# A change to a kernel

A Trainium2 kernel in raw Bass. Each change is traced through the code before it is run; then its result is given, and at the end why.

## The inputs

From the reference program:

~~~python
D_MODEL = 2048
BATCH = 1
SEQ = 256
DEPTH = 2
N_MIXERS = 4
N_REPEAT = max(DEPTH // N_MIXERS, 1)
BLK = 128
NEG = -1e30
EPS = 1e-6
F32 = jnp.float32
REL_BUCKETS = 32
REL_MAX_DIST = 2048
REL_HEADS = 32
MLA_HEADS = 16
MLA_Q_RANK = 512
MLA_KV_RANK = 512
MLA_NOPE = 128
MLA_ROPE = 64
MLA_V = 128
ROPE_THETA = 10000.0
SWA_Q_HEADS = 32
SWA_KV_HEADS = 4
SWA_HEAD_DIM = 64
SWA_WINDOW = 128
DIL_HEADS = 32
DIL_HEAD_DIM = 64
DIL_PAIRS = ((128, 1), (512, 4), (2048, 16))
FOX_HEADS = 16
FOX_HEAD_DIM = 128
D_FF = 5632
CONV_WIDTH = 3
kernel_name = 'hybrid_interleaved_mla_swa_dilated_fox'
_drawn_inputs = setup_inputs
def setup_inputs(seed: int = 0) -> dict:
    key = jax.random.key(seed)
    ks = iter(jax.random.split(key, 32))
    R, D = N_REPEAT, D_MODEL
    def w(shape, fan_in):
        return jax.random.normal(next(ks), shape, F32) * fan_in ** -0.5
    def gain(shape):
        return 1.0 + 0.02 * jax.random.normal(next(ks), shape, F32)
    def small(shape, scale):
        return scale * jax.random.normal(next(ks), shape, F32)
    x = jax.random.normal(next(ks), (BATCH, SEQ, D), F32)
    offset = jax.random.randint(next(ks), (BATCH, 1), 0, 1024, dtype=jnp.int32)
    positions = offset + jnp.arange(SEQ, dtype=jnp.int32)[None, :]
    swa_qkv = (SWA_Q_HEADS + 2 * SWA_KV_HEADS) * SWA_HEAD_DIM
    return {
        'x': x,
        'positions': positions,
        'rel_bias': small((REL_BUCKETS, REL_HEADS), 0.3),
        'norm_mix': gain((DEPTH, D)),
        'norm_ffn': gain((DEPTH, D)),
        'mla_w_in': w((R, D, MLA_Q_RANK + MLA_KV_RANK + MLA_ROPE), D),
        'mla_g_q': gain((R, MLA_Q_RANK)),
        'mla_g_kv': gain((R, MLA_KV_RANK)),
        'mla_w_qb': w((R, MLA_Q_RANK, MLA_HEADS * (MLA_NOPE + MLA_ROPE)), MLA_Q_RANK),
        'mla_w_kvb': w((R, MLA_KV_RANK, MLA_HEADS * (MLA_NOPE + MLA_V)), MLA_KV_RANK),
        'mla_w_o': w((R, MLA_HEADS * MLA_V, D), MLA_HEADS * MLA_V),
        'swa_w_qkv': w((R, D, swa_qkv), D),
        'swa_b_qkv': small((R, swa_qkv), 0.02),
        'swa_sinks': small((R, SWA_Q_HEADS), 0.5),
        'swa_w_o': w((R, SWA_Q_HEADS * SWA_HEAD_DIM, D), SWA_Q_HEADS * SWA_HEAD_DIM),
        'swa_b_o': small((R, D), 0.02),
        'dil_w_qkv': w((R, D, 3 * DIL_HEADS * DIL_HEAD_DIM), D),
        'dil_w_o': w((R, DIL_HEADS * DIL_HEAD_DIM, D), DIL_HEADS * DIL_HEAD_DIM),
        'fox_w_in': w((R, D, 3 * FOX_HEADS * FOX_HEAD_DIM + FOX_HEADS), D),
        'fox_b_f': 2.0 + small((R, FOX_HEADS), 0.5),
        'fox_w_o': w((R, FOX_HEADS * FOX_HEAD_DIM, D), FOX_HEADS * FOX_HEAD_DIM),
        'ffn_w_in': w((DEPTH, D, 2 * D_FF), D),
        'ffn_conv_w': w((DEPTH, CONV_WIDTH, 2 * D_FF), CONV_WIDTH),
        'ffn_conv_b': small((DEPTH, 2 * D_FF), 0.01),
        'ffn_w_out': w((DEPTH, D_FF, D), D_FF),
        'final_norm': gain((D,)),
    }
def setup_inputs(seed=0):
    import zlib
    import numpy as np
    out = dict(_drawn_inputs(seed))
    spreads = {}
    factors = {'norm_mix': 5.507,
     'norm_ffn': 2.704,
     'mla_g_q': 8.0,
     'mla_g_kv': 8.0,
     'swa_b_qkv': 3.205,
     'swa_sinks': 31.234,
     'swa_b_o': 24.264,
     'ffn_conv_b': 5.372,
     'final_norm': 7.424}
    for name, (base, spread) in spreads.items():
        noise = np.random.default_rng([zlib.crc32(name.encode()), seed]).standard_normal(out[name].shape)
        drawn = base * np.exp(spread * noise) if base else spread * noise
        out[name] = __import__('jax').numpy.asarray(drawn.astype(out[name].dtype))
    for name, factor in factors.items():
        out[name] = (out[name] * factor).astype(out[name].dtype)
    return out
~~~

## The kernel

This version passes the check below. Parts that the changes do not touch are left out, as marked.

~~~python
import math
from contextlib import ExitStack
import numpy as np
import concourse.bass as bass
from concourse import mybir
F32 = mybir.dt.float32
F32R = mybir.dt.float32r
I32 = mybir.dt.int32
ALU = mybir.AluOpType
ACT = mybir.ActivationFunctionType
P = 128
T = 256
D = 2048
KT = D // P
FF = 5632
FT = FF // P
RANK = 512
HEADS_A, NOPE, ROPE, VDIM = 16, 128, 64, 128
# ... lines 19 to 24 left out
SLOTS = 4
CH = 1024
EARLY = 2
AHEAD = 8
# ... lines 29 to 37 left out
PC_END = PC_CONVB + 2 * CT
class Phase:
    def __init__(self, chunk0, chunks, group0, groups):
        self.c0, self.n, self.g0, self.ng = chunk0, chunks, group0, groups
        self.c1, self.g1 = chunk0 + chunks, group0 + groups
def phases():
    out, c, g = {}, 0, 0
    for name, n, m in (("a_in", 18, 3), ("a_q", 16, 8), ("a_kv", 16, 8), ("a_out", 32, 4),
                       ("f0_in", 176, 22), ("f0_out", 88, 4), ("b_in", 40, 5), ("b_out", 32, 4),
                       ("f1_in", 176, 22), ("f1_out", 88, 4)):
        out[name] = Phase(c, n, g, m)
# ... lines 49 to 57 stand in the diff
    return scores, 4 - scores, 6 - scores
OUT_BANKS = [(4 * (PH["f1_out"].g1 % 2) + 2 * k) % 8 for k in range(4)]
class Lin:
    def __init__(self, c, k=0, i=None):
        self.c, self.k, self.i = c, k, i
    def __add__(self, d):
        return Lin(self.c + d, self.k, self.i)
    def __sub__(self, d):
        return self + (-d)
    def times(self, m):
        return Lin(self.c * m, self.k * m, self.i)
    def over(self, d):
        assert self.i is None or self.k % d == 0
        return Lin(self.c // d, self.k // d, self.i)
    def mod(self, d):
        assert self.i is None or self.k % d == 0
        return self.c % d
    @property
    def v(self):
        return self.c if self.i is None else self.i * self.k + self.c
# ... lines 78 to 83 left out
class Steps:
    def __init__(self, eng, sem):
        self.eng, self.sem, self.n, self.at = eng, sem, 0, None
# ... lines 87 to 90 left out
    def sync(self):
        self.eng.wait_ge(self.sem, Lin(self.n, *(self.at or ())).v)
    def loop(self, start, end, per, body):
        n0 = self.n
        def inner(i):
            self.n, self.at = n0 - start * per, (per, i)
            body(i)
            assert self.n == n0 - start * per + per, f"steps in the loop: {self.n - n0 + start * per}"
# ... lines 99 to 105 stand in the diff
    def region(nbytes):
        at = top[0]
        top[0] += (nbytes + 31) // 32 * 32
        assert top[0] <= nc.sbuf_usable_end, (top[0], nc.sbuf_usable_end)
        return at
    def place(name, shape, dt, at):
        return nc.alloc_sbuf_tensor_at(name, shape, dt, offset=at)
    def new(name, shape, dt=F32):
        return place(name, shape, dt, region(int(np.prod(shape[1:])) * 4))
    raw = [new(f"raw{s}", [P, CH]) for s in range(SLOTS)]
    w_hi = [new(f"w_hi{s}", [P, CH], F32R) for s in range(SLOTS)]
    w_lo = [new(f"w_lo{s}", [P, CH], F32R) for s in range(SLOTS)]
# ... lines 118 to 122 left out
    up = new("up", [P, 4, T + 2])
    par = new("par", [P, 7 * P])
    ident = new("ident", [P, P])
    ones = new("ones", [P, P])
    inv_rms = new("inv_rms", [P, T])
    rs_col = new("rs_col", [P, 6])
    sqa = new("sqa", [P, T])
    eps = new("eps", [P, 2])
# ... lines 131 to 140 left out
    yt = place("yt", [P, 2, D], F32, ra)
# ... lines 142 to 157 left out
    rg = region(FT * 2 * T * 4)
    r_o = rg + 57344
    op_ffn = place("op_ffn", [P, FT, 2, T], F32R, rg)
    op_att = place("op_att", [P, KT, 2, T], F32R, r_o)
    op_lat = place("op_lat", [P, 8, 2, T], F32R, r_o)
    onehot = place("onehot", [BUCKETS + 1, 384], F32, rg + 20480)
    relb = place("relb", [BUCKETS + 1, HEADS_B], F32, rg + 22016)
    q_nope = place("q_nope", [P, HEADS_A, T], F32, rg)
# ... lines 166 to 171 stand in the diff
    rsq = place("rsq", [P, T], F32, r_o + 18944)
    rsk = place("rsk", [P, T], F32, r_o + 19968)
    sqb = place("sqb", [P, T], F32, r_o + 20992)
    ang = place("ang", [P, T], F32, r_o + 22016)
    turn = place("turn", [P, T], F32, r_o + 23040)
    posi = place("posi", [P, T], I32, r_o + 24064)
    invf = place("invf", [P, 1], F32, r_o + 25088)
    q_win = place("q_win", [P, KT, T], F32, rg)
    win_bias = place("win_bias", [P, HEADS_B, T], F32, rg + 24576)
    v_win = cv[:, 2:4, :]
    bvrow = up[:, 0, 2:T + 2]
    ctx = ExitStack()
    with ctx:
# ... lines 185 to 191 stand in the diff
        rope_in = sem("rope_in")
        mask_in = sem("mask_in")
        bias_out = sem("bias_out")
        win_bias_in = sem("win_bias_in")
        sinks_in = sem("sinks_in")
        stored = sem("stored")
        const_set = sem("const_set")
        bias_row_product = sem("bias_row_product")
        brow_ready = sem("brow_ready")
        raw_full = [sem(f"raw_full{s}") for s in range(SLOTS)]
# ... lines 202 to 206 left out
        operand_in_cv = sem("operand_in_cv")
        operand_hi = sem("operand_hi")
        operand_lo = sem("operand_lo")
        squares_added = sem("squares_added")
        norm_sum = sem("norm_sum")
        norm_root_taken = sem("norm_root_taken")
# ... lines 213 to 242 left out
        outputs_lo = sem("outputs_lo")
        y_scaled = sem("y_scaled")
        last_squares = sem("last_squares")
        y_transposed = sem("y_transposed")
        y_act = sem("y_act")
        y_dve = sem("y_dve")
        block = ctx.enter_context(nc.Block())
# ... lines 250 to 278 stand in the diff
            rest = PH["a_kv"].c0
            repeat(sp, 0, (CHUNKS - rest) // SLOTS, lambda i: [load(Lin(rest + k, SLOTS, i)) for k in range(SLOTS)])
            for k in range(4):
                half, cols = k // 2, slice(k % 2 * (D // 2), (k % 2 + 1) * (D // 2))
                sp.wait_ge(y_act, k + 1)
                sp.wait_ge(y_dve, k + 1)
                sp.dma_start(out[half * P:(half + 1) * P, cols], yt[:, half, cols]).then_inc(stored, 16)
            sp.wait_ge(stored, 64)
            sp.wait_ge(bias_out, 16)
        @block.tensor
        def _(pe):
            mm = nc.tensor.matmul
            def feature_tile(bank, whi, wlo, op, start, stop, cols=T):
                def high():
                    return mm(ps[:, bank, 0:2 * T], whi, op, start=start, stop=stop)
                def low():
                    return mm(ps[:, bank, 0:T], wlo, op[:, 0, :], start=False, stop=False)
# ... lines 296 to 300 left out
            def w_chunk(n, op, kt0, first, last, b0, tiles=(0, 1, 2, 3)):
                s = n.mod(SLOTS)
# ... lines 303 to 309 left out
            def token_chunk(n, op, kt0, first, last, bank, wcols):
                s = n.mod(SLOTS)
                for half in range(2):
                    t0 = half * P
                    for k in range(2):
                        hi, lo = op[:, kt0 + k, 0, t0:t0 + P], op[:, kt0 + k, 1, t0:t0 + P]
                        o = ps[:, bank + half, 0:T]
                        mm(o, hi, wcols(w_hi[s], k), start=first and k == 0, stop=False)
                        mm(o, hi, wcols(w_lo[s], k), start=False, stop=False)
                        z = mm(o, lo, wcols(w_hi[s], k), start=False, stop=last and k == 1)
# ... lines 320 to 324 left out
            def sum_squares(norm, src, bank, cols=False):
                pe.wait_ge(squares_added, NORM_SQ[norm])
                z = mm(ps[:, bank, 0:T], ones[:, :], src[:, :], start=True, stop=True)
                if cols:
                    for half in range(2):
                        z = mm(ps[:, bank, T + half:T + half + 1], src[:, half * P:(half + 1) * P],
                               ones[:, 0:1], start=True, stop=True)
                z.then_inc(norm_sum, 1)
# ... lines 333 to 346 stand in the diff
            for c in range(2):
                n = Lin(ph.c0 + 16 + c)
                pe.wait_ge(lo_ready, (n + 1).v)
                for k in range(8):
                    w = slice(k * P, (k + 1) * P)
                    z = feature_tile(0, w_hi[n.mod(SLOTS)][:, w], w_lo[n.mod(SLOTS)][:, w],
                                     op_in[:, 8 * c + k, :, :], c == 0 and k == 0, c == 1 and k == 7)
# ... lines 354 to 356 left out
            pe.wait_ge(c_in, 16)
            mm(ps[0:HEADS_B, 6, 0:384], relb[:, :], onehot[:, :], start=True, stop=True).then_inc(bias_row_product, 1)
            ph = PH["a_q"]
            def rotate(r, bank, src):
                if r.i is not None or r.c >= 1:
                    pe.wait_ge(banks_free, (r + PH["a_q"].g0).v)
# ... lines 363 to 365 left out
                mm(ps[:, bank, 0:T], rot[:, :], src, start=True, stop=True).then_inc(rope_rotated, 1)
            def q_group(k):
                b0 = 3 * (k + 1).mod(2)
                pe.wait_ge(banks_free, (k + (ph.g0 - 1)).v)
                for c in range(2):
                    n = k.times(2) + (ph.c0 + c)
                    s = n.mod(SLOTS)
# ... lines 373 to 379 left out
            pe.wait_ge(operand_lo, OP0["lat"] + 1)
# ... lines 381 to 384 left out
            sum_squares(2, sqb, 7)
# ... lines 386 to 397 left out
            pe.wait_ge(operand_lo, OP0["lat"] + 2)
            pe.wait_ge(rope_read, 7)
            pe.wait_ge(norm_root_taken, 3)
# ... lines 401 to 481 left out
            def groups(ph, op, kts, first_wait, norm=None, rs_cols=False, start=0, end=None):
                per = kts // 2
                turns = (ph.n // (2 * per)) if end is None else end
                def body(i, first=False):
                    for gi in range(2):
                        g = Lin(ph.g0 + gi, 2, i)
                        if first and gi == 1 and norm is not None:
                            pe.wait_ge(norm_root_taken, norm + 1)
# ... lines 490 to 507 left out
            def op_wait(base):
                return lambda c: pe.wait_ge(operand_lo, base + c // 2 + 1) if c % 2 == 0 else None
            attention(0, UNITS_A, scores_a, values_a, attention_banks(PH["a_out"]), PH["a_kv"],
                      early_chunk(PH["a_out"], 1, 0))
            groups(PH["a_out"], op_att, KT, att_wait(UNITS_A), start=EARLY)
            groups(PH["f0_in"], op_in, KT, op_wait(OP0["a_out"]), norm=3)
            groups(PH["f0_out"], op_ffn, FT, op_wait(OP0["f0_in"]))
            ph = PH["b_in"]
            b0 = banks_of(Lin(ph.g0))
            for c in range(8):
                n = Lin(ph.c0 + c)
                op_wait(OP0["f0_out"])(c)
# ... lines 520 to 525 left out
            pe.wait_ge(norm_root_taken, 5)
# ... lines 527 to 538 left out
            def values_b(u, bank):
                p = u.mod(2)
                for hh in range(2):
                    r = slice(64 * hh, 64 * hh + 64)
                    mm(ps[r, bank, 0:T], st_vb[:, p, 0, :], probs_t[p][:, hh, 0:T], start=True, stop=False)
                    z = mm(ps[r, bank, P:T], st_vb[:, p, 1, :], probs_t[p][:, hh, T:384], start=False, stop=True)
                return z
            attention(UNITS_A, UNITS_B, scores_b, values_b, attention_banks(PH["b_out"]), ph,
                      early_chunk(PH["b_out"], 2, UNITS_A))
            groups(PH["b_out"], op_att, KT, att_wait(UNITS_A + UNITS_B), start=EARLY)
            groups(PH["f1_in"], op_in, KT, op_wait(OP0["b_out"]), norm=5)
            groups(PH["f1_out"], op_ffn, FT, op_wait(OP0["f1_in"]))
            def transposes(q, src, bank):
                pe.wait_ge(y_scaled, q + 1)
                for half in range(2):
                    if q == 3 and half == 1:
                        pe.wait_ge(norm_root_taken, 7)
                    for j in range(4):
                        z = nc.tensor.transpose(ps[:, bank + half, j * P:(j + 1) * P],
                                                src(j)[:, half * P:(half + 1) * P], ident[:, :])
                    z.then_inc(y_transposed, 1)
            yb = OUT_BANKS
            pe.wait_ge(banks_free, PH["f1_out"].g1 - 1)
            transposes(0, lambda j: h[:, j, :], yb[0])
            transposes(1, lambda j: h[:, 4 + j, :], yb[1])
            pe.wait_ge(banks_free, PH["f1_out"].g1)
            transposes(2, lambda j: h[:, 8 + j, :], yb[2])
            pe.wait_ge(squares_added, NORM_SQ[6])
            pe.wait_ge(last_squares, 1)
            for half in range(2):
                tokens = slice(half * P, (half + 1) * P)
                o = ps[:, yb[3] + 1, half:half + 1]
                mm(o, sqa[:, tokens], ones[:, 0:1], start=True, stop=False)
                for j in range(4):
                    z = mm(o, cg[:, j, tokens], ones[:, 0:1], start=False, stop=j == 3)
            z.then_inc(norm_sum, 1)
            transposes(3, lambda j: cv[:, j, :], yb[3])
        @block.scalar
        def _(act):
            f = nc.scalar.activation
            def split(n, cols=CH):
                if n.i is None and n.c >= CHUNKS:
                    return
                s = n.mod(SLOTS)
                act.wait_ge(raw_full[s], (n.over(SLOTS).times(16) + 16).v)
                if n.i is not None or n.c >= SLOTS:
                    act.wait_ge(chunk_used, (n - (SLOTS - 1)).v)
                f(w_hi[s][:, 0:cols], raw[s][:, 0:cols], ACT.Copy).then_inc(hi_ready, 1)
            def b_half(g, last_chunk, tiles=4, bias=None):
                act.wait_ge(chunk_used, (last_chunk + 1).v)
                if g.i is not None or g.c >= 1:
                    act.wait_ge(banks_free, g.v)
                b0 = 4 * g.mod(2)
                if bias is None:
                    f(half_b[:, 0:tiles, :], ps[:, b0:b0 + tiles, T:2 * T], ACT.Copy).then_inc(b_copied, 1)
                    return
                for j in range(tiles):
# ... lines 596 to 602 stand in the diff
                act.wait_ge(const_set, 1)
                z = f(dst, ps[:, bank, 0:T], ACT.Sqrt, bias=eps[:, 1:2] if scale != 1.0 else eps[:, 0:1],
                      scale=1.0 / width / scale ** 2)
# ... lines 606 to 625 stand in the diff
                    f(cos[:, :], cos[:, :], ACT.Sin).then_inc(trig_ready, 1)
                if c == 11:
                    b_half(Lin(0), Lin(7))
                if c == 15:
                    norm_root(1, rsq[:, :], 2, RANK, scale=(NOPE + ROPE) ** -0.5)
                    op_high(Lin(OP0["lat"]), op_lat[:, 0:4, 0, :])
                if c == 19:
                    b_half(Lin(1), Lin(15))
                if c == 21:
                    b_half(Lin(2), Lin(17), tiles=1)
                    act.wait_ge(bias_row_product, 1)
                    f(brow[:, :], ps[0:HEADS_B, 6, 0:384], ACT.Copy).then_inc(brow_ready, 1)
            ph = PH["a_q"]
            def q_group(k, cols):
# ... lines 640 to 642 left out
                f(half_b[:, 0:3, :], ps[:, b0:b0 + 3, T:2 * T], ACT.Copy).then_inc(b_copied, 1)
                for c in range(2):
                    split(k.times(2) + (ph.c0 + AHEAD_2 + c), cols)
                    if c == 0 and k.i is None and k.c == 1:
                        op_high(Lin(OP0["lat"] + 1), op_lat[:, 4:8, 0, :])
            q_group(Lin(0), 2 * QCOLS)
            norm_root(2, rsk[:, :], 7, RANK)
# ... lines 650 to 654 left out
            def kv_group(k, splits=True):
# ... lines 656 to 658 left out
                f(v_mla[:, :, sl(k.times(T), T)], ps[:, b0 + 2:b0 + 4, 0:T], ACT.Copy).then_inc(v_ready, 1)
                b_half(g, k.times(2) + (ph.c0 + 1), tiles=2)
                if splits:
                    for c in range(2):
                        split(k.times(2) + (ph.c0 + AHEAD_2 + c))
# ... lines 664 to 666 left out
            def attention(u0, units, banks, sinks, out_high, place_q=None):
                def exps(u):
                    p = u.mod(2)
                    act.wait_ge(maxima_done, (u + u0 + 1).v)
                    for hh in range(2):
                        for q, cols in ((0, slice(0, P)), (1, slice(P, 384))):
                            k = 2 * hh + q
                            z = f(scores_sb[:, p, hh, cols], scores_sb[:, p, hh, cols], ACT.Exp,
                                  bias=neg_max[:, p, k:k + 1], accum_out=exp_sums[:, p, k:k + 1])
                    if sinks:
                        for hh in range(2):
                            z = f(sink_exps[:, p, 2 * hh:2 * hh + 2], neg_max[:, p, 2 * hh:2 * hh + 2], ACT.Exp,
                                  bias=sinkc[:, sl(u.times(2) + hh, 1)])
                    z.then_inc(exps_done, 1)
                def pt_copy(u):
# ... lines 682 to 684 left out
                    f(probs_t[u.mod(2)][:, :, :], ps[:, banks[1]:banks[1] + 2, 0:384],
                      ACT.Copy).then_inc(probs_t_copied, 1)
# ... lines 687 to 714 left out
            def residual(ph, kts, k0, bias=None):
                per = kts // 2
                def body(i, t=0):
                    for j in range(2 * per):
                        split(Lin(ph.c0 + AHEAD + j + 2 * per * t, 2 * per, i))
                        gi, at = divmod(j, per)
                        if at == per - 5:
                            b_half(Lin(ph.g0 + gi + 2 * t, 2, i), Lin(ph.c0 + (gi + 1) * per - 1 + 2 * per * t, 2 * per, i),
                                   bias=bias and (lambda m: par[:, sl(Lin(bias + 4 * gi + m, 8, i), 1)]))
# ... lines 724 to 761 left out
            def place_q(u):
# ... lines 763 to 766 left out
                f(st_qb[:, u.mod(2), :], q_win[:, sl(u, 1), :], ACT.Copy).then_inc(q_placed, 1)
            def both_halves(dst, kv):
                for d in range(2):
                    z = f(dst[64 * d:64 * d + 64, :], cv[64 * (kv % 2):64 * (kv % 2) + 64, kv // 2, :], ACT.Copy)
# ... lines 771 to 777 left out
            attention(UNITS_A, UNITS_B, banks, True,
                      lambda u, o=banks[2]: f(op_att[:, sl(u, 1), 0, :], ps[:, o + u.mod(2), 0:T], ACT.Copy), place_q)
            for c in range(SLOTS, AHEAD):
                split(Lin(PH["b_out"].c0 + c))
            residual(PH["b_out"], KT, OP0["b_out"], bias=PC_BO)
            norm_root(5, inv_rms[:, :], 4 - 4 * (PH["f1_in"].g0 % 2), D)
            ffn_in(PH["f1_in"], 1, OP0["f1_in"])
            residual(PH["f1_out"], FT, None)
            act.wait_ge(banks_free, PH["f1_out"].g1)
            f(cg[:, :, :], h[:, KT - 4:KT, :], ACT.Square).then_inc(last_squares, 1)
            act.wait_ge(norm_sum, 7)
            f(rs_col[:, 4:6], ps[:, OUT_BANKS[3] + 1, 0:2], ACT.Sqrt, bias=eps[:, 0:1],
              scale=1.0 / D).then_inc(norm_root_taken, 1)
            act.wait_ge(sqrt_done, 1)
            for half in range(2):
                for q in (0, 2):
                    act.wait_ge(y_transposed, 2 * q + half + 1)
                    f(yt[:, half, q * 512:(q + 1) * 512], ps[:, OUT_BANKS[q] + half, :], ACT.Copy,
                      scale=rs_col[:, 4 + half:5 + half]).then_inc(y_act, 1)
        @block.vector
        def _(dve):
            v = nc.vector
            done = Steps(dve, dve_done)
            def split(n, cols=CH):
                if n.i is None and n.c >= CHUNKS:
                    return
                s = n.mod(SLOTS)
                dve.wait_ge(hi_ready, (n + 1).v)
                v.tensor_tensor(w_lo[s][:, 0:cols], raw[s][:, 0:cols], w_hi[s][:, 0:cols].bitcast(F32),
                                ALU.subtract).then_inc(lo_ready, 1)
# ... lines 808 to 811 left out
            def gains(k, src, gain, tiles=4):
                if k.i is not None or k.c >= 1:
                    dve.wait_ge(operand_lo, k.v)
                for j in range(tiles):
                    z = v.tensor_scalar(cv[:, j, :], src(j), col(gain + j), None, ALU.mult)
                z.then_inc(operand_in_cv, 1)
            def op_low(k, dst, hi):
                dve.wait_ge(operand_hi, (k + 1).v)
                v.tensor_tensor(dst, cv[:, :, :], hi.bitcast(F32), ALU.subtract).then_inc(operand_lo, 1)
# ... lines 821 to 836 stand in the diff
                    done(v.reciprocal(d, d))
                done.sync()
            def angles():
                dve.wait_ge(rope_in, 5 * 16)
                done(v.tensor_copy(turn[:, :], posi[:, :]))
                done.sync()
                done(v.tensor_scalar(ang[:, :], turn[:, :], invf[:, 0:1], None, ALU.mult))
                done.sync()
                magic = 1.5 * 2.0 ** 23
                done(v.tensor_scalar(turn[:, :], ang[:, :], 1.0 / (2 * math.pi), magic, ALU.mult, ALU.add))
# ... lines 847 to 852 left out
                for c in (c1, c2, c3):
                    done(v.scalar_tensor_tensor(ang[:, :], turn[:, :], -c, ang[:, :], ALU.mult, ALU.add))
# ... lines 855 to 859 left out
                done(v.tensor_scalar(turn[:, :], cos[:, :], math.pi, -2 * math.pi, ALU.is_gt, ALU.mult))
# ... lines 861 to 864 left out
            def sum_banks(g, tiles, dst, src=None):
                dve.wait_ge(b_copied, (g + 1).v)
                b0 = 4 * g.mod(2)
                return v.tensor_tensor(dst, ps[:, b0:b0 + tiles, 0:T], half_b[:, 0:tiles, :], ALU.add)
            def over_rms(g, tiles, dst, r):
                sum_banks(g, tiles, dst).then_inc(banks_free, 1)
                dve.wait_ge(banks_free, (g + 1).v)
                return v.tensor_tensor(dst, dst, spread(r[:, :], tiles), ALU.mult)
# ... lines 873 to 875 left out
            def latent(g, r, gain):
                dve.wait_ge(operand_lo, OP0["lat"] + g)
                for j in range(4):
                    z = v.scalar_tensor_tensor(cv[:, j, :], cg[:, j, :], col(Lin(gain + j)), r[:, :], ALU.mult, ALU.mult)
                z.then_inc(operand_in_cv, 1)
            ph = PH["a_in"]
            for c in range(AHEAD, ph.n + AHEAD_2):
# ... lines 883 to 891 stand in the diff
                    inverse(1, [rsq[:, :]])
                    latent(0, rsq, PC_GQ)
                    operand(Lin(OP0["lat"]), op_lat, Lin(0))
                if c == 19:
                    dve.wait_ge(operand_in_cv, OP0["lat"] - 3)
                    over_rms(Lin(1), 4, cg[:, :, :], inv_rms).then_inc(lat_ready, 1)
                    dve.wait_ge(lat_ready, 2)
                if c == 21:
                    sum_banks(Lin(2), 1, xk[:, :]).then_inc(banks_free, 1)
                    dve.wait_ge(banks_free, 3)
                    v.tensor_tensor(xk[:, :], xk[:, :], inv_rms[:, :], ALU.mult).then_inc(k_rope_ready, 1)
            dve.wait_ge(k_rope_ready, 1)
            dve.wait_ge(trig_ready, 1)
            ph = PH["a_q"]
            def rope_finish(r, bank, x, dst):
                done(v.tensor_tensor(xc[:, 0, :], x, cos[:, :], ALU.mult))
                dve.wait_ge(rope_rotated, (r + 1).v)
                v.tensor_tensor(xc[:, 1, :], ps[:, bank, 0:T], sin[:, :], ALU.mult).then_inc(rope_read, 1)
# ... lines 910 to 913 left out
            def q_group(k, cols, last=False):
                dve.wait_ge(b_copied, (k + (ph.g0 + 1)).v)
                b0 = 3 * (k + 1).mod(2)
                v.tensor_tensor(q_nope[:, sl(k.times(2), 2), :], ps[:, b0:b0 + 2, 0:T], half_b[:, 0:2, :],
                                ALU.add).then_inc(q_ready, 1)
                v.tensor_tensor(xr[:, k.mod(2), :], ps[:, b0 + 2, 0:T], half_b[:, 2, :],
# ... lines 920 to 927 left out
                for c in range(2):
                    if k.i is None and k.c == 1 and c == 1:
                        operand(Lin(OP0["lat"] + 1), op_lat, Lin(4))
                    if last and c == 1:
                        rope_finish(Lin(8), 3, xr[:, 1, :], q_rope[:, UNITS_A - 1:UNITS_A, :])
                    split(k.times(2) + (ph.c0 + AHEAD_2 + c), cols)
            q_group(Lin(0), 2 * QCOLS)
            inverse(2, [rsk[:, :]])
# ... lines 936 to 940 left out
            def kv_group(k, splits=True):
                g = k + ph.g0
                sum_banks(g, 2, k_nope[:, sl(k.times(2), 2), :]).then_inc(banks_free, 1)
                if splits:
                    for c in range(2):
                        split(k.times(2) + (ph.c0 + AHEAD_2 + c))
# ... lines 947 to 1023 left out
            def residual(ph, kts, k0, gain, static=False):
                per = kts // 2
                turns = ph.n // (2 * per)
                def body(i, t=0):
                    for j in range(2 * per):
                        split(Lin(ph.c0 + AHEAD + j + 2 * per * t, 2 * per, i))
                        gi, at = divmod(j, per)
                        tile0 = Lin(4 * gi + 8 * t, 8, i)
                        if static and t == turns - 1 and gi == 1 and 6 <= at < 9:
                            if at == 6:
                                dve.wait_ge(squares_added, NORM_SQ[6])
# ... lines 1035 to 1063 left out
            def ffn_in(ph, layer, k0):
                def body(i):
                    for j in range(16):
# ... lines 1067 to 1078 left out
                        if j == 13:
                            dve.wait_ge(silu_ready, Lin(FFN_TURNS * layer + 1, 1, i).v)
                            v.tensor_tensor(cv[:, :, :], cv[:, :, :], cg[:, :, :], ALU.mult).then_inc(operand_in_cv, 1)
                        if j == 15:
                            operand(Lin(k0, 1, i), op_ffn, Lin(0, 4, i))
                            dve.wait_ge(operand_lo, Lin(k0 + 1, 1, i).v)
# ... lines 1085 to 1088 left out
            dve.wait_ge(operand_lo, OP0["a_out"] + 4)
            dve.wait_ge(const_set, 2)
            dve.wait_ge(conv_in, 16)
            ffn_in(PH["f0_in"], 0, OP0["f0_in"])
            residual(PH["f0_out"], FT, OP0["f0_out"], PC_MIX + KT)
            inverse(4, [inv_rms[:, :], rs_col[:, 2:4]])
            ph = PH["b_in"]
            dve.wait_ge(operand_lo, OP0["f0_out"] + 4)
            for j in range(SLOTS):
                split(Lin(ph.c0 + AHEAD + j))
            scaled(Lin(ph.g0), 2, cg[:, 0:2, :], inv_rms)
# ... lines 1100 to 1104 left out
            v.tensor_scalar(nsink[:, :], sinkc[:, :], -1.0, None, ALU.mult).then_inc(nsink_ready, 1)
            dve.wait_ge(nsink_ready, 1)
            for half in range(2):
                v.scalar_tensor_tensor(v_win[:, half, :], ps[:, b0 + 2 + half, 0:T], rs_col[:, 2 + half:3 + half],
                                       bvrow, ALU.mult, ALU.add).then_inc(v_win_ready, 1)
            def b_body(i):
                for j in range(16):
                    split(Lin(ph.c0 + AHEAD + SLOTS + j, 16, i))
                    if j in (7, 15):
                        gi = j // 8
                        scaled(Lin(ph.g0 + 1 + gi, 2, i), 4, cg[:, :, :], inv_rms)
                        for m in range(4):
                            done(v.tensor_scalar(q_win[:, sl(Lin(4 * gi + m, 8, i), 1), :], cg[:, m, :],
                                                 col(Lin(PC_BQKV + 4 * gi + m, 8, i)), DH ** -0.5, ALU.add, ALU.mult))
                        done.sync()
            done.loop(0, 2, 10, b_body)
            banks = attention_banks(PH["b_out"])
            attention(UNITS_A, UNITS_B, banks, 12,
                      lambda p, hh, q: st_b[:, p, hh, P:T] if q == 0 else st_b[:, p, hh, :],
                      True,
                      lambda u, o=banks[2]: v.tensor_tensor(op_att[:, sl(u, 1), 1, :], ps[:, o + u.mod(2), 0:T],
                                                op_att[:, sl(u, 1), 0, :].bitcast(F32), ALU.subtract))
            for c in range(SLOTS, AHEAD):
                split(Lin(PH["b_out"].c0 + c))
            residual(PH["b_out"], KT, OP0["b_out"], PC_FFN + KT)
            inverse(5, [inv_rms[:, :]])
            dve.wait_ge(operand_lo, OP0["b_out"] + 4)
            ffn_in(PH["f1_in"], 1, OP0["f1_in"])
            residual(PH["f1_out"], FT, None, None, static=True)
            for m in range(4):
                z = v.tensor_scalar(cv[:, m, :], h[:, KT - 4 + m, :], col(Lin(PC_FIN + KT - 4 + m)), None, ALU.mult)
            z.then_inc(y_scaled, 1)
            dve.wait_ge(norm_root_taken, 7)
            v.reciprocal(rs_col[:, 4:6], rs_col[:, 4:6]).then_inc(sqrt_done, 1)
            dve.wait_ge(sqrt_done, 1)
            for half in range(2):
                for q in (1, 3):
                    dve.wait_ge(y_transposed, 2 * q + half + 1)
                    v.tensor_scalar(yt[:, half, q * 512:(q + 1) * 512], ps[:, OUT_BANKS[q] + half, :],
                                    rs_col[:, 4 + half:5 + half], None, ALU.mult).then_inc(y_dve, 1)
        @block.gpsimd
        def _(pool):
            g_ = nc.gpsimd
            done = Steps(pool, pool_done)
# ... lines 1149 to 1154 stand in the diff
                done.sync()
                for j in range(4):
                    z = g_.tensor_tensor(acc[:, :], acc[:, :], tmp[:, j, :], ALU.add)
                    if j < 3:
                        done(z)
# ... lines 1160 to 1180 stand in the diff
            pool.dma_start(mask[:, :], c_mask).then_inc(mask_in, 16)
            pool.wait_ge(q_ready, UNITS_A)
            pool.wait_ge(q_rope_ready, 1 + UNITS_A)
            def stage(u, u0, copies, read, staged, place):
                if u.i is not None or u.c >= 2:
                    pool.wait_ge(read, (u + u0 - 1).v)
                    g_.tensor_tensor(fence[:, place:place + 1], ones[:, 0:1], ones[:, 0:1], ALU.mult)
                copies(u, u.mod(2)).then_inc(staged, 1)
            def q_a(u):
                def copies(u, p):
                    g_.tensor_copy(st_q[:, p, :, :], q_nope[:, sl(u.times(2), 2), :])
                    return g_.tensor_copy(st_r[:, p, :], q_rope[:, sl(u, 1), :])
                stage(u, 0, copies, scores_done, queries_staged, 2 + u.mod(2))
            def v_a(u):
                def copies(u, p):
                    return g_.tensor_copy(st_v[:, p, :, :], v_mla[:, :, sl(u.times(T), T)])
# ... lines 1197 to 1213 left out
            def residual_squares(ph, sq0):
                def body(i):
                    for gi in range(2):
                        pool.wait_ge(banks_free, Lin(ph.g0 + gi + 1, 2, i).v)
                        squares(h[:, sl(Lin(4 * gi, 8, i), 4), :], cg[:, :, :], sqa, None)
                        pool.wait_ge(squares_added, Lin(sq0 + gi + 1, 2, i).v)
                done.loop(0, 2, 8, body)
            residual_squares(PH["a_out"], SQ0["a_out"])
            pool.wait_ge(norm_sum, 4)
            done(g_.memset(sqa[:, :], 0.0))
            g_.memset(up[:, :, 0:2], 0.0).then_inc(const_set, 1)
            done.sync()
            residual_squares(PH["f0_out"], SQ0["f0_out"])
            pool.wait_ge(norm_sum, 5)
            done(g_.memset(sqa[:, :], 0.0))
            done.sync()
            pool.wait_ge(chunk_used, PH["f0_out"].c1)
            pool.wait_ge(bias_out, 16)
            pool.dma_start(sinkc[:, :], bass.AP(swa_sinks.tensor, 0, [[0, P], [1, HEADS_B]])).then_inc(sinks_in, 16)
            pool.dma_start(bvrow, bass.AP(swa_b_v.tensor, 0, [[0, P], [1, T]])).then_inc(sinks_in, 16)
# ... lines 1234 to 1267 left out
            pool.wait_ge(norm_sum, 6)
            done(g_.memset(sqa[:, :], 0.0))
            done.sync()
            for gi in range(3):
                pool.wait_ge(banks_free, PH["f1_out"].g0 + gi + 1)
                squares(h[:, 4 * gi:4 * gi + 4, :], cg[:, :, :], sqa, None)
                pool.wait_ge(squares_added, SQ0["f1_out"] + gi + 1)
def tables():
    ident = np.eye(P, dtype=np.float32)
    rot = np.zeros((P, P), np.float32)
    half = ROPE // 2
    for m in range(P):
        b, r = divmod(m, ROPE)
        if r < half:
            rot[b * ROPE + r + half, m] = -1.0
        else:
            rot[b * ROPE + r - half, m] = 1.0
    invf = (np.float32(THETA) ** (-np.arange(half, dtype=np.float32) / half)).astype(np.float32)
    invf = np.tile(invf, P // half).reshape(P, 1)
# ... lines 1287 to 1297 left out
    return {"c_ident": ident, "c_rot": rot, "c_invf": invf, "c_mask": mask, "c_onehot": onehot}
def kernel(**inputs):
# ... lines 1300 to 1302 left out
    at = lambda name, *shape: np.asarray(inputs[name]).reshape(shape)
    rows = lambda *names: np.concatenate([at(n, -1, P) for n in names])
    params = np.zeros((PC_END, P), np.float32)
    params[0:PC_END0] = rows("norm_mix", "norm_ffn", "final_norm", "mla_g_q", "mla_g_kv", "swa_b_qkv", "swa_b_o")
    params[PC_CONVW:] = rows("ffn_conv_w", "ffn_conv_b")
# ... lines 1308 to 1317 left out
    w_in = at("mla_w_in", D, 2 * RANK + ROPE)
# ... lines 1319 to 1321 left out
    w = at("mla_w_qb", RANK, UNITS_A, 2, NOPE + ROPE)
    w = np.concatenate([w[..., :NOPE].reshape(RANK, UNITS_A, 2 * NOPE), w[..., NOPE:].reshape(RANK, UNITS_A, 2 * ROPE)],
                       axis=2).reshape(RANK, -1)
    fill(PH["a_q"].c0, w, [QCOLS * u for u in range(UNITS_A)], QCOLS)
    fill(PH["a_kv"].c0, at("mla_w_kvb", RANK, HEADS_A * (NOPE + VDIM)), blocks(0, 8))
    fill(PH["a_out"].c0, at("mla_w_o", HEADS_A * VDIM, D), blocks(0, 4))
    fill(PH["b_out"].c0, at("swa_w_o", HEADS_B * DH, D), blocks(0, 4))
    w = at("swa_w_qkv", D, QKV_B)
    fill(PH["b_in"].c0, w, [4 * COLS] + blocks(0, 4))
    for layer in range(2):
        w = at("ffn_w_in", 2, D, 2 * FF)[layer]
        fill(PH[f"f{layer}_in"].c0, w, [b * FF + COLS * j for j in range(FFN_TURNS) for b in range(2)])
# ... lines 1334 to 1339 stand in the diff
        "weights": stream.reshape(CHUNKS * P, CH),
        "swa_b_v": np.ascontiguousarray(at("swa_b_qkv", -1)[QKV_B - T:]).reshape(1, T),
        "swa_sinks": at("swa_sinks", 1, HEADS_B),
    }
    args = []
    arrays.update(tables())
    for name, a in arrays.items():
        args.append(nc.dram_tensor(name, a.shape, mybir.dt.from_np(a.dtype), kind="ExternalInput").ap())
    y = nc.dram_tensor("y", (T, D), F32, kind="ExternalOutput").ap()
    build(nc, *args, y)
    r = run(nc, [arrays], core_ids=[0])
    return r.results[0]["y"].reshape(1, T, D)
~~~

## The check

Each version is built for the chip and then run in the instruction-level simulator with its race detector on. The run must end, and the outputs must be finite and agree with the reference within bounds. A version can fail by a data race, a semaphore race, a deadlock, NaN or inf, wrong values, a read of memory that it has not written, or a refusal by the build. The simulator fills memory that was never written with NaN and refuses most reads of bytes that still belong to an earlier tile.

## Change 1, to the kernel above

~~~diff
--- before.py
+++ after.py
@@ -49,9 +49,10 @@
         c, g = c + n, g + m
     return out, c
 PH, CHUNKS = phases()
-OP0 = {"x": 0, "lat": 4, "a_out": 6, "f0_in": 10, "f0_out": 21, "b_out": 25, "f1_in": 29}
-SQ0 = {"x": 0, "lat": 4, "a_out": 6, "f0_out": 10, "b_out": 14, "f1_out": 18}
-NORM_SQ = [4, 5, 6, 10, 14, 18, 21]
+XP = 8
+OP0 = {"x": 0, "lat": 8, "a_out": 10, "f0_in": 14, "f0_out": 25, "b_out": 29, "f1_in": 33}
+SQ0 = {"lat": 0, "a_out": 2, "f0_out": 6, "b_out": 10, "f1_out": 14}
+NORM_SQ = [None, 1, 2, 6, 10, 14, 17]
 UNITS_A, UNITS_B = HEADS_A // 2, HEADS_B // 2
 def attention_banks(ph_out):
     scores = 4 * (ph_out.g0 % 2)
@@ -99,7 +100,7 @@
         if end > start:
             repeat(self.eng, start, end, inner)
         self.n, self.at = n0 + (end - start) * per, None
-def build(nc, xt, positions, rel_bias, params, weights, swa_b_v, swa_sinks, c_ident, c_rot, c_invf, c_mask,
+def build(nc, xt, x_rows, positions, rel_bias, params, weights, swa_b_v, swa_sinks, c_ident, c_rot, c_invf, c_mask,
           c_onehot, out):
     bias_dram = nc.dram_tensor("bias_rows", [HEADS_B, P, 384], F32, kind="Internal").ap()
     top = [(nc.sbuf_base + 63) // 64 * 64]
@@ -166,6 +167,9 @@
     q_rope = place("q_rope", [P, UNITS_A, T], F32, rg + 16384)
     k_nope = place("k_nope", [P, HEADS_A, T], F32, rg + 24576)
     v_mla = place("v_mla", [P, 2, HEADS_A * VDIM], F32, rg + 40960)
+    x_tok = place("x_tok", [P, 2, D], F32, rg)
+    x_sq = place("x_sq", [P, 2, D], F32, rg + 2 * D * 4)
+    diag = place("diag", [P, T], F32, r_o + 25600)
     cos = place("cos", [P, T], F32, r_o + 16384)
     sin = place("sin", [P, T], F32, r_o + 17408)
     rot = place("rot", [P, P], F32, r_o + 18432)
@@ -185,7 +189,10 @@
         ps = ctx.enter_context(nc.psum_tensor("ps", [P, 8, 512], F32))
         def sem(name):
             return ctx.enter_context(nc.semaphore(name))
-        x_in = [sem(f"x_in{q}") for q in range(4)]
+        x_in = [sem(f"x_in{q}") for q in range(XP)]
+        x_rows_in = sem("x_rows_in")
+        x_rms = sem("x_rms")
+        x_diag = sem("x_diag")
         c_in = sem("c_in")
         par_in = sem("par_in")
         conv_in = sem("conv_in")
@@ -250,29 +257,29 @@
         @block.sync
         def _(sp):
             def x_tiles(q):
-                sp.dma_start(h[:, 4 * q:4 * q + 4, :], xt[:, 4 * q * T:4 * (q + 1) * T]).then_inc(x_in[q], 16)
+                sp.dma_start(h[:, 2 * q:2 * q + 2, :], xt[:, 2 * q * T:2 * (q + 1) * T]).then_inc(x_in[q], 16)
             def load(n, cols=CH):
                 s = n.mod(SLOTS)
                 if n.i is not None or n.c >= SLOTS:
                     sp.wait_ge(lo_ready, (n - (SLOTS - 1)).v)
                 sp.dma_start(raw[s][:, 0:cols], weights[sl(n.times(P), P), 0:cols]).then_inc(raw_full[s], 16)
             sp.dma_start(par[:, 0:P], params[:, 0:P]).then_inc(par_in, 16)
-            x_tiles(0)
-            load(Lin(0))
-            x_tiles(1)
-            load(Lin(1))
-            x_tiles(2)
-            load(Lin(2))
-            x_tiles(3)
-            load(Lin(3))
+            for q in range(SLOTS):
+                x_tiles(q)
+                load(Lin(q))
+            for q in range(SLOTS, XP):
+                x_tiles(q)
             sp.dma_start(ident[:, :], c_ident).then_inc(c_in, 16)
+            for half in range(2):
+                sp.dma_start(x_tok[:, half, :], x_rows[half * P:(half + 1) * P, :]).then_inc(x_rows_in, 16)
+            load(Lin(SLOTS))
             sp.dma_start(par[:, P:PC_END], params[:, P:PC_END]).then_inc(conv_in, 16)
             sp.dma_start(rot[:, :], c_rot).then_inc(rope_in, 16)
             sp.dma_start(invf[:, :], c_invf).then_inc(rope_in, 16)
             sp.dma_start(posi[:, :], bass.AP(positions.tensor, 0, [[0, P], [1, T]])).then_inc(rope_in, 16)
             sp.dma_start(onehot[:, :], c_onehot).then_inc(rope_in, 16)
             sp.dma_start(relb[0:BUCKETS, :], rel_bias).then_inc(rope_in, 16)
-            for c in range(SLOTS, PH["a_q"].c0):
+            for c in range(SLOTS + 1, PH["a_q"].c0):
                 load(Lin(c))
             for c in range(PH["a_q"].c0, PH["a_q"].c1):
                 load(Lin(c), 2 * QCOLS)
@@ -333,14 +340,15 @@
             ph = PH["a_in"]
             for g in range(2):
                 for c in range(8):
-                    if g == 0 and c % 2 == 0:
-                        pe.wait_ge(operand_lo, OP0["x"] + c // 2 + 1)
+                    if g == 0:
+                        pe.wait_ge(operand_lo, OP0["x"] + c + 1)
                     if g == 1 and c == 0:
                         pe.wait_ge(norm_root_taken, 1)
                     w_chunk(Lin(ph.c0 + g * 8 + c), op_in, 2 * c, c == 0, c == 7,
                             banks_of(Lin(g)) if c == 0 else 4 * (g % 2)).then_inc(chunk_used, 1)
                     if g == 0 and c == 6:
-                        sum_squares(0, sqa, 4)
+                        pe.wait_ge(x_diag, 1)
+                        mm(ps[:, 4, 0:T], ones[:, :], diag[:, :], start=True, stop=True).then_inc(norm_sum, 1)
                     if g == 1 and c == 3:
                         sum_squares(1, sqa, 2)
             banks_of(Lin(2))
@@ -596,7 +604,7 @@
                     z = f(half_b[:, j, :], ps[:, b0 + j, T:2 * T], ACT.Identity, bias=bias(j))
                 z.then_inc(b_copied, 1)
             def op_high(k, dst):
-                act.wait_ge(operand_in_cv, (k - 3).v)
+                act.wait_ge(operand_in_cv, (k - (OP0["lat"] - 1)).v)
                 f(dst, cv[:, :, :], ACT.Copy).then_inc(operand_hi, 1)
             def norm_root(norm, dst, bank, width, scale=1.0, cols=None):
                 act.wait_ge(norm_sum, norm + 1)
@@ -606,20 +614,28 @@
                 if cols is not None:
                     z = f(rs_col[:, cols:cols + 2], ps[:, bank, T:T + 2], ACT.Sqrt, bias=eps[:, 0:1], scale=1.0 / width)
                 z.then_inc(norm_root_taken, 1)
+            act.wait_ge(const_set, 1)
+            f(rs_col[:, 0:1], eps[:, 0:1], ACT.Sqrt)
             act.wait_ge(par_in, 16)
-            for q in range(4):
+            for q in range(XP):
                 act.wait_ge(x_in[q], 16)
-                for m in range(4 * q, 4 * q + 4):
+                for m in range(2 * q, 2 * q + 2):
                     z = f(op_in[:, m, 0, :], h[:, m, :], ACT.Copy, scale=par[:, PC_MIX + m:PC_MIX + m + 1])
                 z.then_inc(operand_hi, 1)
                 split(Lin(q))
-            for c in range(SLOTS, AHEAD):
-                split(Lin(c))
+                if q == 5:
+                    act.wait_ge(x_rows_in, 32)
+                    for half in range(2):
+                        z = f(x_sq[:, half, :], x_tok[:, half, :], ACT.Square, accum_out=rs_col[:, 4 + half:5 + half])
+                    z.then_inc(x_rms, 1)
+                    act.wait_ge(x_rms, 1)
+                    f(rs_col[:, 0:2], rs_col[:, 4:6], ACT.Sqrt, bias=eps[:, 0:1], scale=1.0 / D).then_inc(x_rms, 1)
             ph = PH["a_in"]
             for c in range(AHEAD, ph.n + AHEAD_2):
                 split(Lin(c), CH if c < ph.n else 2 * QCOLS)
-                if c == 10:
-                    norm_root(0, inv_rms[:, :], 4, D)
+                if c == 9:
+                    act.wait_ge(norm_sum, 1)
+                    f(inv_rms[:, :], ps[:, 4, 0:T], ACT.Copy).then_inc(norm_root_taken, 1)
                 if c == AHEAD + 1:
                     act.wait_ge(angle_ready, 1)
                     f(sin[:, :], sin[:, :], ACT.Sin)
@@ -821,16 +837,23 @@
             def operand(k, op, tile0):
                 op_low(k, op[:, sl(tile0, 4), 1, :], op[:, sl(tile0, 4), 0, :])
             dve.wait_ge(par_in, 16)
-            for q in range(4):
+            for q in range(XP):
                 dve.wait_ge(x_in[q], 16)
                 dve.wait_ge(operand_hi, q + 1)
-                for m in range(4 * q, 4 * q + 4):
+                for m in range(2 * q, 2 * q + 2):
                     z = v.scalar_tensor_tensor(op_in[:, m, 1, :], h[:, m, :], par[:, PC_MIX + m:PC_MIX + m + 1],
                                                op_in[:, m, 0, :].bitcast(F32), ALU.mult, ALU.subtract)
                 z.then_inc(operand_lo, 1)
                 split(Lin(q))
-            for c in range(SLOTS, AHEAD):
-                split(Lin(c))
+                if q == 6:
+                    dve.wait_ge(x_rms, 2)
+                    done(v.reciprocal(rs_col[:, 0:2], rs_col[:, 0:2]))
+                    done.sync()
+                    dve.wait_ge(c_in, 16)
+                    for half in range(2):
+                        z = v.tensor_scalar(diag[:, half * P:(half + 1) * P], ident[:, :], rs_col[:, half:half + 1],
+                                            None, ALU.mult)
+                    z.then_inc(x_diag, 1)
             def inverse(norm, dst):
                 dve.wait_ge(norm_root_taken, norm + 1)
                 for d in dst:
@@ -883,9 +906,8 @@
                 split(Lin(c), CH if c < ph.n else 2 * QCOLS)
                 if c == AHEAD:
                     angles()
-                if c == 10:
-                    inverse(0, [inv_rms[:, :]])
                 if c == 11:
+                    dve.wait_ge(norm_root_taken, 1)
                     over_rms(Lin(0), 4, cg[:, :, :], inv_rms).then_inc(lat_ready, 1)
                     dve.wait_ge(lat_ready, 1)
                 if c == 15:
@@ -1149,6 +1171,7 @@
             g_.memset(ones[:, :], 1.0)
             g_.memset(eps[:, 0:1], EPS)
             g_.memset(sqa[:, :], 0.0)
+            g_.memset(sqb[:, :], 0.0)
             g_.memset(eps[:, 1:2], EPS * (NOPE + ROPE)).then_inc(const_set, 1)
             def squares(src, tmp, acc, k):
                 done(g_.tensor_tensor(tmp, src, src, ALU.mult))
@@ -1160,21 +1183,13 @@
                         done.sync()
                 z.then_inc(squares_added, 1)
             pool.wait_ge(const_set, 1)
-            for q in range(4):
-                pool.wait_ge(x_in[q], 16)
-                squares(h[:, 4 * q:4 * q + 4, :], up[:, :, 0:T], sqa, q)
-                pool.wait_ge(squares_added, q + 1)
-            pool.wait_ge(norm_sum, 1)
-            done(g_.memset(sqa[:, :], 0.0))
-            done(g_.memset(sqb[:, :], 0.0))
-            done.sync()
             pool.wait_ge(rope_in, 5 * 16)
             g_.memset(relb[BUCKETS:BUCKETS + 1, :], 1.0).then_inc(brow_ready, 1)
             pool.wait_ge(brow_ready, 1)
             for g in range(2):
                 pool.wait_ge(lat_ready, g + 1)
                 squares(cg[:, :, :], up[:, :, 0:T], (sqa, sqb)[g], 4 + g)
-                pool.wait_ge(squares_added, 5 + g)
+                pool.wait_ge(squares_added, 1 + g)
             pool.wait_ge(norm_sum, 3)
             pool.wait_ge(chunk_used, PH["a_in"].c1)
             done(g_.memset(sqa[:, :], 0.0))
@@ -1334,6 +1349,7 @@
         fill(PH[f"f{layer}_out"].c0, at("ffn_w_out", 2, FF, D)[layer], blocks(0, 4))
     arrays = {
         "xt": np.ascontiguousarray(at("x", T, KT, P).transpose(2, 1, 0)).reshape(P, KT * T),
+        "x_rows": at("x", T, D),
         "positions": at("positions", 1, T),
         "rel_bias": at("rel_bias", BUCKETS, HEADS_B),
         "params": np.ascontiguousarray(params.T),
~~~

### Trace

1. Hunks in order.
 - Constants: `XP = 8`; `OP0["lat"]` goes from 4 to 8 and later entries rise by 4; `SQ0` and `NORM_SQ` drop the four x counts.
 - `build` gains `x_rows`.
 - New placements: `x_tok` at rg, `x_sq` at rg + 2·D·4, `diag` at r_o + 25600.
 - New semaphores `x_rows_in`, `x_rms`, `x_diag`; `x_in` grows to eight.
 - SP: x arrives in eight pieces, then ident, two `x_rows` halves, `load(Lin(4))`, and then the parameter, rope, onehot and relb DMAs.
 - PE: waits per chunk on `operand_lo`; norm 0 becomes a ones × diag product into bank 4.
 - ACT: `op_high` offset; an early Sqrt; eight x pieces; Squares with accumulators at q == 5; `inv_rms` copied at c == 9.
 - DVE: eight pieces; reciprocal and diag at q == 6; at c == 11 a wait replaces the inverse.
 - Pool: the four x squares blocks are removed; `sqb` is cleared at the start.
 - Host: `x_rows` is added.

2. Operand counts at the start. ACT increments `operand_hi` once per q, and DVE increments `operand_lo` once per q, reaching 8. PE waits for `c + 1`, so 1 at c = 0, 4 at c = 3, 8 at c = 7. Chunk c uses tiles 2c and 2c+1, and piece q fills tiles 2q and 2q+1. These agree.

3. Squares counts. Pool now increments `squares_added` to 1 and 2 for the latents, and `NORM_SQ[1] = 1`, `NORM_SQ[2] = 2`. The residual after a_out starts at 2 and adds four, giving `NORM_SQ[3] = 6`. The later entries 10, 14 and 17 follow as 6+4, 10+4 and 14+3. These are consistent.

4. Can the new norm chain stall the first group?
 - ACT at q = 5 needs `x_rows_in` 32, and SP issues both halves without a wait in front of them.
 - `load(Lin(4))` needs `lo_ready` 1, which DVE gives after piece 0.
 - ACT split 5 needs `chunk_used` 2, and DVE at q = 6 needs `x_rms` 2, set by ACT in piece 5.
 - PE reaches `x_diag` after chunk 6, which needs only operands and `lo_ready` 7. DVE gives these before its q == 6 block.
 - ACT at c = 9 needs split 9, with `chunk_used` 6, and then `norm_sum` 1.
 - PE group 1 needs `norm_root_taken` 1, which that copy gives.
 No cycle appears here.

5. Operands of the chain. `ones` and `eps` are set by Pool before `const_set`, which ACT waits on. Its Sqrt leads to DVE and `x_diag`, so PE is ordered after the memsets. `ident` is covered by `dve.wait_ge(c_in, 16)`. The product of ones and diag puts rs_col of each token in every partition, which is what `inv_rms` needs. DVE finishes its reciprocal through `done.sync()` before diag is made. Bank 4 is free in the first group, which accumulates in banks 0 to 3.

6. Bytes of the new placements. `x_tok` is 2·2048·4 = 16384 bytes, rg to rg + 16384. `x_sq` runs rg + 16384 to rg + 32768, and its half 0 ends at rg + 24576. `diag` covers r_o + 25600 to 26624, past `invf`, which starts at 25088 and is 4 bytes. Which other names lie under `x_sq`? `onehot` is at rg + 20480 with 384·4 = 1536 bytes, ending at rg + 22016. `relb` starts at rg + 22016, with 32 heads giving 128 bytes. Both lie inside half 0 of `x_sq`, on the first 33 partitions.

7. Who writes those bytes, and in what order?
 - SP issues `sp.dma_start(onehot[:, :], c_onehot).then_inc(rope_in, 16)` and then the relb DMA. The waiting load before them asks only for `lo_ready` 1.
 - ACT writes `f(x_sq[:, half, :], x_tok[:, half, :], ACT.Square, ...)` after split 5. That split waits for `raw_full[1]` at 32, the completion of load 5, which SP issues after onehot and relb.
 Does the completion of load 5 imply completion of onehot? The Trainium skill's DMA page says completion is not FIFO per issuing engine, and that only the full 16 means all data landed. ACT has no wait on `rope_in` before q == 5. The printed waits on it are Pool's and DVE's `5 * 16`; DVE's comes in `angles()` at c == 8, after the squares. In the other direction SP does not wait for `x_rms`. Between the two writes to the same bytes there is thus no wait on `rope_in`, only ACT's wait for load 5.

8. A second pair on the same bytes. Pool, with its x squares removed, goes from `const_set` to `pool.wait_ge(rope_in, 5 * 16)` and then `g_.memset(relb[BUCKETS:BUCKETS + 1, :], 1.0)`. Neither engine's waits put that memset before or after ACT's Square. This is an unordered write pair. If the tables land first and ACT's write follows, the operands of PE's `mm(ps[0:HEADS_B, 6, 0:384], relb[:, :], onehot[:, :], ...)` hold squares of x, so the bias would also be wrong if PE gets that far.

9. Uses of `OP0["lat"]` that the diff leaves alone. `latent` waits for `operand_lo` at 8 + g, which the eight x pieces satisfy for g = 0. `op_high` now uses k − 7, giving 1 for k = 8, correct. DVE at c == 19 still has `dve.wait_ge(operand_in_cv, OP0["lat"] - 3)`. It was 4 − 3 = 1 and is now 5. Who increments `operand_in_cv` by then? The x pieces do not. `latent(0, ...)` at c == 15 gives one. The next printed sources, the second latent and `gains`, belong to later work of the same DVE queue, so the count stays at 1. DVE cannot pass c == 19 on any schedule: a certain hang.

10. Ranking. The hang is certain, but it stands at the second latent, after chunk 19. The missing order in step 8 is just as fixed in the code, since no schedule supplies an edge. Its accesses run at piece 5, well before c == 19. A detector that follows ordering should report the `x_sq` overlap with `relb` as it runs, before the queues stop. The forecast is a data race first, with the DVE hang as the close alternative should the race not be reported until a run ends.

Verdict before the run: it fails with a data race (chance of passing: 2 in 100).

### Result

The version failed with a data race.

~~~text
RaceCondition: Single-core race (core 0)
WRITE(x_sq_111) without proper synchronization with prior op WRITE(relb_105) which is Pool instruction #10, but this WRITE is only synchronized with Pool instructions through #9.
Prior Instruction I-11952 :  PL Memset wait:S[rope_in]>=80 out=[dt.float32@relb_105_set+1024:[[32, 1], [1, 32]]] mode=Const constant=1065353216  update:S[brow_ready]++1
Current Instruction I-7326 : ACT Activation wait:S[x_rows_in]>=32 out=[dt.float32@x_sq_111_set:[[4096, 128], [1, 2048]], dt.float32@rs_col_70_set+4:[[6, 128], [1, 1]]] in=[dt.float32@x_tok_110_set:[[4096, 128], [1, 2048]], 0, 1, 0] func=ActivationFunctionType.Square 
~~~

## Trying a fix

Step 8 found this pair: Pool #10 is the memset of `relb` row 32, released at `rope_in` 80; the ACT write is half 0 of `x_sq`, after `x_rows_in`. Disjoint bytes also cure step 7. Step 9's stale offset must become `OP0["lat"] - 7`.

~~~diff
--- before.py
+++ after.py
@@ -169,5 +169,5 @@
     v_mla = place("v_mla", [P, 2, HEADS_A * VDIM], F32, rg + 40960)
     x_tok = place("x_tok", [P, 2, D], F32, rg)
-    x_sq = place("x_sq", [P, 2, D], F32, rg + 2 * D * 4)
+    x_sq = place("x_sq", [P, 2, D], F32, rg + 24576)
     diag = place("diag", [P, T], F32, r_o + 25600)
     cos = place("cos", [P, T], F32, r_o + 16384)
@@ -916,5 +916,5 @@
                     operand(Lin(OP0["lat"]), op_lat, Lin(0))
                 if c == 19:
-                    dve.wait_ge(operand_in_cv, OP0["lat"] - 3)
+                    dve.wait_ge(operand_in_cv, OP0["lat"] - 7)
                     over_rms(Lin(1), 4, cg[:, :, :], inv_rms).then_inc(lat_ready, 1)
                     dve.wait_ge(lat_ready, 2)
~~~

`x_sq` now spans rg + 24576 to rg + 40960, above `relb`, which ends at rg + 22144. It shares bytes with `k_nope`, which DVE writes after its wait for `x_rms` 2. The c == 19 wait returns to 1, which the first latent supplies. The space total is unchanged. The remaining risk is a count in left-out lines that still assumes four x pieces, or another race hidden so far. Chance of passing: 84 in 100.

The patched version passed the check.

The run confirms that the patched version, not run on a chip, ends with agreeing outputs and no reported race. Moving `x_sq` to rg + 24576 cures the fault: its bytes now miss `onehot` and `relb`. No wait was added and nothing of the change is given up. The c == 19 hunk was not tested alone; by the printed lines it is needed. No further place to mend shows.

## Why change 1 failed

The rule, from the code and the message: two engines' writes to the same bytes need a wait between them. In the passing kernel no second engine is printed writing the memset's bytes that early; `x_sq` did not exist, and Pool reached the memset after its x squares.

A chip would be exposed: the Trainium skill's architecture page calls unsynchronised access to the same memory a real hazard. A Square after the tables leaves squares of x in `relb` and `onehot`, which PE would multiply into the bias if step 9's wait let it get that far (not run).

The trace in hindsight. The forecast was right. Steps 6 and 8 decided it, by adding up `x_sq` over `relb` and finding no wait.

The result settles step 8. It does not settle step 7: the pair of the table DMAs and Square is not named.

Step 9's hang was not run. The printed lines leave `operand_in_cv` at 1 against a wait for 8 − 3 = 5, so it is likely real. The patched version does not have it: its wait is for `OP0["lat"] - 7`, which is 1.

To carry over. When a change places a scratch buffer at a hand-chosen offset in a shared region, add up its byte range against every name placed there, and find a wait, or a chain of waits, between any two accesses to the overlap by different engines or by an engine and a DMA, of which at least one is a write, and between a DMA's write and any later DMA's access to it. When a base such as `OP0["lat"]` shifts, recheck each wait that derives a different semaphore's count from it.
